# A change to a kernel

A Trainium2 kernel in raw Bass. Each change is traced through the code before it is run; then its result is given, and at the end why.

## The inputs

From the reference program:

~~~python
D_MODEL = 2048
BATCH = 1
SEQ = 256
DEPTH = 1
DEC_BATCH = 8
DEC_SEQ = 4
PAST_LEN = 2048
PAGE_SIZE = 128
N_META = 16
ATTN_WIDTH = D_MODEL // 2
N_HEADS = 8
HEAD_DIM = ATTN_WIDTH // N_HEADS
N_KV_HEADS = 4
ROT_DIM = HEAD_DIM // 4
N_IDX_HEADS = 8
IDX_DIM = 64
IDX_ROT_DIM = IDX_DIM // 4
TOPK_MAX = 256
POOL_WIDTH = D_MODEL - ATTN_WIDTH
POOL_WINDOWS = (2, 4, 8, 16)
POOL_GROUP = POOL_WIDTH // len(POOL_WINDOWS)
POOL_CTX = max(POOL_WINDOWS) - 1
MIX_WIDTH = ATTN_WIDTH + POOL_WIDTH
D_FF = 5632
CONV_WIDTH = 3
ROPE_THETA = 500000.0
Q_BLOCK = 128
LN_EPS = 1e-5
DEEPNORM_ALPHA = (2.0 * DEPTH) ** 0.25
DEEPNORM_BETA = (8.0 * DEPTH) ** -0.25
IN_SIZES = (N_HEADS * HEAD_DIM, N_KV_HEADS * HEAD_DIM, N_KV_HEADS * HEAD_DIM,
            N_IDX_HEADS * IDX_DIM, IDX_DIM, N_IDX_HEADS, POOL_WIDTH)
IN_WIDTH = sum(IN_SIZES)
IN_OFFSETS = tuple(int(o) for o in np.cumsum(IN_SIZES)[:-1])
kernel_name = "hymba_dsa_pool_convffn_deepnorm_step"
~~~

The reference program's inputs, by name, type and shape:

~~~text
x_prompt: float32 [1, 256, 2048]
x_sample: float32 [8, 4, 2048]
cache_k: float32 [1, 160, 128, 4, 128]
cache_v: float32 [1, 160, 128, 4, 128]
cache_idx_k: float32 [1, 160, 128, 64]
state_pool: float32 [1, 8, 15, 1024]
state_conv: float32 [1, 8, 2, 11264]
page_table: int32 [8, 16]
meta_tokens: float32 [16, 2048]
w_in: float32 [1, 2048, 3656]
w_pool: float32 [1, 4, 256, 256]
pool_scale: float32 [1, 1024]
w_out: float32 [1, 2048, 2048]
ln1_g: float32 [1, 2048]
ln1_b: float32 [1, 2048]
w_up: float32 [1, 2048, 11264]
conv_w: float32 [1, 3, 11264]
conv_b: float32 [1, 11264]
w_down: float32 [1, 5632, 2048]
ln2_g: float32 [1, 2048]
ln2_b: float32 [1, 2048]
~~~

## The kernel

This version passes the check below. Parts that the changes do not touch are left out, as marked.

~~~python
import numpy as np
import concourse.bass as bass
from concourse import mybir
from contextlib import ExitStack
D = 2048
META, SEQ, DB, DQ = 16, 256, 8, 4
TP = META + SEQ
TS = DB * DQ
T = TP + TS
NH, KVH, HD = 8, 4, 128
IH, ID = 8, 64
PAST, PAGE = 2048, 128
NPG = PAST // PAGE
NPAGES = DB * NPG
NPHYS = NPAGES + NPAGES // 4
TOPK_P = min(256, SEQ // 4)
# ... lines 17 to 22 left out
ALPHA = 2.0 ** 0.25
SCALE = HD ** -0.5
NEG = float(np.finfo(np.float32).min)
FAR = 1.0e30
KB = D // 128
FB = DFF // 128
CK, CW = 2, 512
RING = 3
IKW = ID + IH
IQ0, IK0, Q0 = 0, 8, 10
KS, PS, VS = 26, 34, 50
MO, AO = 58, 74
# ... lines 35 to 39 left out
SL_IQ, SL_Q, SL_K, SL_P, SL_V, SL_M, SL_A, SL_UP = 0, 1, 3, 4, 6, 7, 11, 15
SL_DN = SL_UP + NUP
M0 = META - 2
# ... lines 43 to 50 stand in the diff
P_EXT = CTX + TP + DB * (CTX + DQ)
PS0 = CTX + TP
P_OUT = PS0 - CTX
# ... lines 54 to 64 stand in the diff
    return n % RING
def loads(n):
    return n // RING + 1
def key_page(j):
# ... lines 69 to 78 stand in the diff
          ident_c, e8_c, sel_c, new_c, rope_c, count_c,
          yT, kT_out, vT_out, ikT_out, pT_out, cT_out):
    f32, f32r, i32 = mybir.dt.float32, mybir.dt.float32r, mybir.dt.int32
    ALU, ACT, AX = mybir.AluOpType, mybir.ActivationFunctionType, mybir.AxisListType
# ... lines 83 to 87 left out
    def put(name, shape, dt=f32, where=None):
        if where is None:
            where = region(4 * int(np.prod(shape[1:])))
        return nc.alloc_sbuf_tensor_at(name, shape, dt, offset=where)
    xr = region(2 * KB * T * 4)
    x_hi = put("x_hi", [128, KB, T], f32r, xr)
# ... lines 94 to 100 stand in the diff
    w_lo = put("w_lo", [128, RING, CK * CW], f32r)
    ident = put("ident", [128, 128])
# ... lines 103 to 119 left out
    spread = put("spread", [128, 2, 128])
# ... lines 121 to 128 left out
    r2 = region(KB * T * 4)
# ... lines 130 to 136 stand in the diff
    pooled = put("pooled", [128, 8, T], f32, r3)
# ... lines 138 to 140 left out
    r4 = region(8 * P_EXT * 4)
    iq_t = put("iq_t", [128, 4, T], f32, r4)
# ... lines 143 to 149 stand in the diff
    o_sb = put("o_sb", [128, 2, 512], f32, r5)
    o_new = put("o_new", [128, 2, 512], f32, r5 + 4096)
    o_mix = put("o_mix", [128, 2, 128], f32, r5 + 8192)
    ln_a = put("ln_a", [128, 9, NQ], f32, r5)
    q_t = put("q_t", [128, NH, T])
    q_pad = put("q_pad", [128, DB, NH, 16])
    q_new = put("q_new", [128, 2, NH, 16])
    stat = put("stat", [128, 18])
# ... lines 158 to 163 left out
    v_tok = put("v_tok", [128, 3, 512])
    sc = put("sc", [128, SEG])
# ... lines 166 to 168 left out
    pick = put("pick", [128, KVH, 44], f32, r7)
# ... lines 170 to 186 left out
    with ExitStack() as ctx:
        G = ctx.enter_context(nc.psum_tensor("G", [128, 4, 512], f32))
        A = ctx.enter_context(nc.psum_tensor("A", [128, 4, 512], f32))
        def sem(name):
            return ctx.enter_context(nc.semaphore(name))
        raw_in = [sem(f"raw_in{r}") for r in range(RING)]
# ... lines 193 to 200 stand in the diff
        hi_done, lo_done, chunk_used = sem("hi_done"), sem("lo_done"), sem("chunk_used")
        tile_done, g_free = sem("tile_done"), sem("g_free")
        preset = sem("preset")
        ik_kept, ik_roped, ik_twice = sem("ik_kept"), sem("ik_roped"), sem("ik_twice")
        iq_roped, iq_packed = sem("iq_roped"), sem("iq_packed")
        iw_turned, wtok_kept, wsel_kept = sem("iw_turned"), sem("wtok_kept"), sem("wsel_kept")
        s_raw, s_relu, s_sum, s_kept, s_new = sem("s_raw"), sem("s_relu"), sem("s_sum"), sem("s_kept"), sem("s_new")
        p_raw, p_relu, p_acc, p_causal = sem("p_raw"), sem("p_relu"), sem("p_acc"), sem("p_causal")
        counted, totalled, matrices = sem("counted"), sem("totalled"), sem("matrices")
        q_roped, k_roped, v_turned, v_kept = sem("q_roped"), sem("k_roped"), sem("v_turned"), sem("v_kept")
# ... lines 211 to 217 stand in the diff
        s_top, s_exp, s_rsum, picked = sem("s_top"), sem("s_exp"), sem("s_rsum"), sem("picked")
        pt_t, pt_act, pt_dve = sem("pt_t"), sem("pt_act"), sem("pt_dve")
        pn_t, pn_kept, on_done, on_kept = sem("pn_t"), sem("pn_kept"), sem("on_done"), sem("on_kept")
        v_used, o_kept, o_read, mix_kept = sem("v_used"), sem("o_kept"), sem("o_read"), sem("mix_kept")
        sa_t, sa_hi, sa_lo = sem("sa_t"), sem("sa_hi"), sem("sa_lo")
        shift_mm, shift_kept, shifted, prepared = sem("shift_mm"), sem("shift_kept"), sem("shifted"), sem("prepared")
# ... lines 224 to 233 left out
        def wait_tile(eng, s, j, last):
            if j < 3:
                eng.wait_ge(tile_done, 3 * s + j + 1)
            else:
                eng.wait_ge(chunk_used, last + 1)
        def samples(ap, width, lo, n):
            return ap.rearrange("p (b w) -> p b w", w=width)[:, :, lo:lo + n]
        def page_numbers(engine, first):
            return nc.values_load_multi_w_load_instructions(pt_sb[0:1, first:first + UNIT], engines=[engine],
# ... lines 243 to 278 stand in the diff
                if n < IK0:
# ... lines 280 to 316 left out
            for n in range(RING, KS + RING):
                load_chunk(n)
                if n < 19 and (n - RING) % 4 != 3:
                    b, j = groups.pop(0)
                    for i, r in enumerate(page_numbers(SPE, NPG * b + 8 * j + 4)):
                        sp.dma_start(ik_b[64 * j:64 * j + 64, b, i, :],
                                     ik_cache[bass.ds(r, 1)].rearrange("a p n -> p (a n)")).then_inc(ik_in[1], 16)
                if n == 20:
                    for dst, src in ((ln1_sb[:], ln1), (ln2_sb[:], ln2), (psc[:], pool_scale), (cnt[:], count_c)):
# ... lines 326 to 335 stand in the diff
                    sp.wait_ge(p_acc, IH)
                    sp.wait_ge(p_raw, IH)
                    sp.wait_ge(iq_packed, 4)
                    sp.dma_start(p_ext[:], pool_ctx).then_inc(ctx_in, 16)
# ... lines 340 to 366 stand in the diff
                load_chunk(n)
            sp.wait_ge(x1_lo, KB)
# ... lines 369 to 384 left out
        def _(pe):
# ... lines 386 to 500 left out
                pe.matmul(A[:, 3, 0:1], matrix[:], sel_k[:, 0:1], start=True, stop=True).then_inc(totalled, 1)
# ... lines 502 to 507 stand in the diff
                if w == 4:
# ... lines 509 to 518 stand in the diff
            def spread_mask(k, bank):
                c = k % 4
                pe.matmul(A[:, bank, :], spread[32 * c:32 * c + 32, k // 4, :], sc[32 * c:32 * c + 32, 0:512],
                          start=True, stop=True).then_inc(mask_rep, 1)
            def pool_map(g):
                pe.wait_ge(windowed, 2 * g + 2)
                for e in range(2):
                    for c in range(2):
                        mm = pe.matmul(A[:, 2 + e, 0:NQ], wp_sb[:, g, c, 128 * e:128 * e + 128],
                                       pooled[:, 2 * g + c, M0:T], start=c == 0, stop=c == 1)
                    mm.then_inc(pool_mm, 1)
            for i in range(32):
# ... lines 531 to 545 left out
                if i == 20:
                    pe.wait_ge(k_roped, KVH)
                    pe.wait_ge(q_padded, DB + 1)
                    for g in range(2):
                        for h in range(KVH):
                            mm = pe.matmul(A[32 * h:32 * h + 32, 2, TS * g:TS * g + TS],
# ... lines 552 to 588 stand in the diff
                                   start=True, stop=True)
                mm.then_inc(pa_s, 1)
            def prompt_turn(n):
# ... lines 592 to 597 stand in the diff
                pe.matmul(A[64:128, 1, 258:362], prob[0:104, 440:504], ident[0:104, 0:104],
                          start=True, stop=True).then_inc(pa_t, 1)
            def prompt_apply(n):
# ... lines 601 to 610 left out
                pe.matmul(out[:, 154:258], v_tok[0:104, 1, h:h + 128], prob_t[0:104, 362:466], start=False, stop=False)
                pe.wait_ge(pa_part, n + 1)
# ... lines 613 to 621 stand in the diff
                            mm = pe.transpose(out, v_t[:, h, t0:t0 + n], ident[:])
# ... lines 623 to 652 stand in the diff
                for h in range(KVH):
                    mm = pe.matmul(A[32 * h:32 * h + 32, 3, 128 * g:128 * g + 128], pick[:, h, o:o + 32],
                                   o_sb[:, b % 2, 128 * h:128 * h + 128], start=b % 4 == 0, stop=False)
                mm.then_inc(o_read, 1)
                if b % 4 == 3:
                    for h in range(KVH):
                        mm = pe.matmul(A[32 * h:32 * h + 32, 3, 128 * g:128 * g + 128], ident[:, 32 * h:32 * h + 32],
                                       o_new[:, g, 128 * h:128 * h + 128], start=False, stop=True)
                    mm.then_inc(o_read, 1)
# ... lines 662 to 710 stand in the diff
# ... lines 711 to 713 left out
                fill(3 * n + 1)
# ... lines 715 to 721 stand in the diff
# ... lines 722 to 799 left out
        def _(pool):
# ... lines 801 to 815 left out
            for i, (t0, n, keys, col) in enumerate(PQ):
# ... lines 817 to 822 stand in the diff
                    pool.tensor_tensor(z[:, k], z[:, k], tmp[:, 0], ALU.subtract).then_inc(centred, 1)
            centre(z1[:, :, M0:T], ln_a, CENTRE[0], 0)
            pool.wait_ge(x1_lo, KB)
# ... lines 826 to 850 left out
        def _(act):
# ... lines 852 to 855 left out
            def hi(n):
                c = slot_of(n)
                width = 8 * IKW if IK0 <= n < Q0 else CK * CW
                act.wait_ge(raw_in[c], 16 * loads(n))
                if n >= RING:
                    act.wait_ge(chunk_used, n - RING + 1)
                act.activation(w_hi[:, c, 0:width], raw[:, c, 0:width], ACT.Copy).then_inc(hi_done, 1)
# ... lines 863 to 921 left out
            def keep_p(s, m0, last):
                for j in range(4):
# ... lines 924 to 927 left out
                    act.activation(samples(p_ext[:, m0 + j, PS0:P_EXT], CTX + DQ, CTX, DQ),
                                   G[:, j, TP:T].rearrange("p (b q) -> p b q", q=DQ), ACT.Copy).then_inc(g_free, 1)
            def keep_scores(b):
# ... lines 931 to 944 stand in the diff
# ... lines 945 to 967 left out
                if i == 20:
                    act.wait_ge(new_done, 1)
                    act.activation(s_all[:, :, PAST:PAST + TS], A[:, 2, 0:2 * TS].rearrange("p (g t) -> p g t", g=2),
# ... lines 971 to 1001 stand in the diff
            def keep_mix(g):
                act.wait_ge(o_read, 5 * (g + 1))
# ... lines 1004 to 1023 stand in the diff
# ... lines 1024 to 1135 left out
        def _(dve):
            own = [0]
            def then(ins):
                own[0] += 1
                ins.then_inc(dve_own, 1)
                dve.wait_ge(dve_own, own[0])
# ... lines 1142 to 1147 left out
            def lo(n):
                c = slot_of(n)
                width = 8 * IKW if IK0 <= n < Q0 else CK * CW
                dve.wait_ge(hi_done, n + 1)
                dve.tensor_tensor(w_lo[:, c, 0:width], raw[:, c, 0:width], w_hi[:, c, 0:width].bitcast(f32),
                                  ALU.subtract).then_inc(lo_done, 1)
# ... lines 1154 to 1262 left out
            def prompt_top(i, rounds):
                _, n, keys, col = PQ[i]
                last = TOPK_P // 8 - 1
                src, buf = p_score[0:n, col:col + keys], p_work[0:n, 0:keys]
                dve.wait_ge(p_causal, 3)
                top_rounds(src, buf, rounds, last)
                if last in rounds:
                    top_mask(src, buf, TOPK_P)
# ... lines 1271 to 1292 left out
                then(dve.tensor_tensor(cand[:].bitcast(i32), cand[:].bitcast(i32), flip_i[:], ALU.bitwise_xor))
# ... lines 1294 to 1303 stand in the diff
                    dve.scalar_tensor_tensor(out=m_lo[:, m, M0:T], in0=A[:, 2 + m % 2, 0:NQ], scalar=psc[:, m:m + 1],
                                             in1=m_hi[:, m, M0:T].bitcast(f32), op0=ALU.mult,
                                             op1=ALU.subtract).then_inc(m_split, 1)
            for i in range(32):
# ... lines 1308 to 1344 left out
                if i == 20:
# ... lines 1346 to 1356 left out
                    dve.wait_ge(k_roped, KVH)
                    dve.wait_ge(late_in, 64)
                if i == 21:
# ... lines 1360 to 1415 stand in the diff
                    dve.wait_ge(pa_t, n)
# ... lines 1417 to 1423 left out
                for i, (t0, rows, keys, col) in enumerate(PQ):
# ... lines 1425 to 1451 stand in the diff
                fill(3 * n + 1)
# ... lines 1453 to 1469 left out
            def norm(z, tmp, blocks, round_, split):
# ... lines 1471 to 1483 left out
                for k in range(KB + 1):
# ... lines 1485 to 1490 left out
                    if split and k:
                        dve.wait_ge(x1_hi, k)
                        dve.tensor_tensor(x_lo[:, k - 1, M0:T], z[:, k - 1], x_hi[:, k - 1, M0:T].bitcast(f32),
                                          ALU.subtract).then_inc(x1_lo, 1)
                        if k >= 4 and k % 2 == 0:
# ... lines 1496 to 1505 stand in the diff
                    unshift(z1q, ln_a, 0)
# ... lines 1507 to 1509 left out
                if f % 4 == 1:
                    s = (f - AO) // 4
# ... lines 1512 to 1521 stand in the diff
            for i in range(NUP):
# ... lines 1523 to 1584 left out
    ident = np.eye(128, dtype=f)
# ... lines 1586 to 1628 left out
    ident, e8, sel, new, rope, count = constants()
    ins = dict(
        xT=by_channel(x).reshape(128, KB * T), w_iq=chunks(wi[:, iq])[0],
        w_ik=np.ascontiguousarray(wi[:, ik].reshape(KB, 128, IKW).transpose(1, 0, 2)).reshape(128, 2, 8 * IKW),
        w_in=chunks(np.concatenate([wi[:, q], wi[:, k], wi[:, v], wi[:, p]], 1)),
        w_out=chunks(a["w_out"][0]), w_up=chunks(a["w_up"][0][:, order]), w_down=chunks(a["w_down"][0]),
        kT_cache=np.ascontiguousarray(a["cache_k"][0].transpose(0, 3, 2, 1)).reshape(NPHYS, 128, 512),
        v_cache=np.ascontiguousarray(a["cache_v"][0]).reshape(NPHYS, 128, 512),
# ... lines 1637 to 1665 left out
~~~

## The check

Each version is built for the chip and then run in the instruction-level simulator with its race detector on. The run must end, and the outputs must be finite and agree with the reference within bounds. A version can fail by a data race, a semaphore race, a deadlock, NaN or inf, wrong values, a read of memory that it has not written, or a refusal by the build. The simulator fills memory that was never written with NaN and refuses most reads of bytes that still belong to an earlier tile.

## Change 1, to the kernel above

~~~diff
--- before.py
+++ after.py
@@ -43,8 +43,7 @@
 NQ = T - M0
 NY = T - META
 PT = TP - M0
-KR = 8
-VX, VR = 10, 16
+KR, VR, VP = 16, 16, 6
 NSTEP, UNIT = 8, 4
 SEG = 544
 NSEG = 4 * SEG
@@ -54,11 +53,11 @@
 U_EXT = PT + DB * (2 + DQ) + 4
 UO = PT + DB * (2 + DQ) - 2
 PQ = ((14, 50, 64, 0), (64, 104, 168, 64), (168, 104, 272, 232))
-FILL = {0: (61, ()), 1: (62, ()), 2: (63, ()), 3: (64, ()), 4: (65, ()), 5: (66, (0, 1)), 6: (None, (2, 3)),
-        7: (67, ()), 8: (None, (4, 5)), 9: (None, (6, 7)), 10: (68, (8, 9)), 11: (None, (10, 11)), 12: (69, ()),
-        13: (None, (12, 13)), 14: (None, (14, 15)), 15: (None, (16, 17)), 16: (70, ()), 17: (None, (18, 19)),
-        18: (None, (20, 21)), 19: (None, (22, 23)), 20: (71, (24, 25)), 21: (None, (26, 27)),
-        22: (None, (28, 29)), 23: (None, (30, 31))}
+TURN = ((58, (0, 1)), (59, (2, 3)), (60, (4, 5)), (61, (6, 7)), (62, ()))
+FILL = {0: (63, (8,)), 1: (None, (9,)), 2: (None, (10,)), 3: (64, (11,)), 4: (None, (12,)), 5: (None, (13,)),
+        6: (65, (14,)), 7: (None, (15,)), 8: (None, (16,)), 9: (66, (17,)), 10: (None, (18,)), 11: (67, (19,)),
+        12: (68, (20,)), 13: (None, (21,)), 14: (None, (22,)), 15: (69, (23,)), 16: (None, (24,)), 17: (None, (25,)),
+        18: (70, (26,)), 19: (None, (27,)), 20: (None, (28,)), 21: (71, (29, 30)), 22: (None, (31,)), 23: (None, ())}
 CENTRE = (range(1, KB), tuple(k for k in range(1, KB) if k not in (2, 5, 8, 11, 14)))
 SUMS = {(2, 0): 0, (2, 3): 1, (3, 2): 2}
 def slot_of(n):
@@ -69,10 +68,10 @@
     step, b, i = j // 16, j // UNIT % 4, j % UNIT
     return NPG * (4 * (step // 4) + b) + 4 * (step % 4) + i
 def units_after(i):
-    twice = (21, 23, 25, 27)
-    if i < 4:
+    twice = (12, 15, 18, 21, 24, 27)
+    if i < 3 or i == 7 or i > 29:
         return range(0)
-    first = i - 4 + sum(d < i for d in twice)
+    first = i - 3 - (i > 7) + sum(d < i for d in twice)
     return range(first, first + 1 + (i in twice))
 def layer(nc, xT, w_iq, w_ik, w_in, w_out, w_up, w_down, kT_cache, v_cache, ik_cache, pages,
           pool_ctx, conv_ctx, w_pool, pool_scale, ln1, ln2, conv_p,
@@ -94,7 +93,8 @@
     x_lo = put("x_lo", [128, KB, T], f32r, xr + KB * T * 4)
     p_tok = put("p_tok", [128, 2, 4, NPG, 32], f32, xr)
     p_new = put("p_new", [128, 2, 128], f32, xr + 2 * NPG * 512)
-    v_ring_x = put("v_ring_x", [128, VX, 512], f32, xr + 2 * NPG * 512 + 1024)
+    v_ring_x = put("v_ring_x", [128, VR - VP, 512], f32, xr + 2 * NPG * 512 + 1024)
+    x_b = put("x_b", [128, KB, T], f32, xr)
     ln_b = put("ln_b", [128, 9, NY], f32, xr)
     raw = put("raw", [128, RING, CK * CW])
     w_hi = put("w_hi", [128, RING, CK * CW], f32r)
@@ -130,7 +130,7 @@
     relu_s = put("relu_s", [128, 2, 2, 512], f32, r2)
     rope_i = put("rope_i", [128, 2, T], f32, r2 + 8192)
     iw_t = put("iw_t", [IH, T], f32, r2 + 8192 + 2432)
-    k_ring = put("k_ring", [128, KR, 512], f32, r2)
+    k_ring = put("k_ring", [128, KR, 512], f32, r2 + 4 * KB * T - 2048 * KR)
     z1 = put("z1", [128, KB, T], f32, r2)
     r3 = region(2 * 8 * T * 4)
     ik_a = put("ik_a", [128, DB, 4, PAGE], f32, r3)
@@ -143,7 +143,7 @@
     iq_s = put("iq_s", [128, TS, IH], f32, r4 + 4864)
     relu_p = put("relu_p", [128, 4, 440], f32, r4 + 4864 + 1024)
     p_ext = put("p_ext", [128, 8, P_EXT], f32, r4)
-    v_ring_p = put("v_ring_p", [128, VR - VX, 512], f32, r4)
+    v_ring_p = put("v_ring_p", [128, VP, 512], f32, r4)
     r5 = region(2 * (PAST + TS) * 4)
     ik_b = put("ik_b", [128, DB, 4, PAGE], f32, r5)
     s_all = put("s_all", [128, 2, PAST + TS], f32, r5)
@@ -193,8 +193,9 @@
         x_in = [sem(f"x_in{c}") for c in range(8)]
         consts_in, late_in, pages_in, ctx_in = sem("consts_in"), sem("late_in"), sem("pages_in"), sem("ctx_in")
         ik_in = [sem("ik_in_a"), sem("ik_in_b"), sem("ik_in_b2")]
-        k_in = [sem(f"k_in{r}") for r in range(KR)]
-        v_in = [sem(f"v_in{r}") for r in range(VR)]
+        k_in = [sem(f"k_in{r}") for r in range(KR // UNIT)]
+        v_first = [sem("v_first0"), sem("v_first1")]
+        v_in = [sem(f"v_in{r}") for r in range(VR // UNIT)]
         x_again, pool_in, conv_in = sem("x_again"), sem("pool_in"), sem("conv_in")
         rows_out, v_out, p_out = sem("rows_out"), sem("v_out"), sem("p_out")
         x_high, x_low = sem("x_high"), sem("x_low")
@@ -211,7 +212,7 @@
         qk_kept, k_used = sem("qk_kept"), sem("k_used")
         new_done, new_kept = sem("new_done"), sem("new_kept")
         windowed, pool_mm, m_high, m_split = sem("windowed"), sem("pool_mm"), sem("m_high"), sem("m_split")
-        s_masked = sem("s_masked")
+        s_masked, new_rep, x_added = sem("s_masked"), sem("new_rep"), sem("x_added")
         pa_s, pa_m, pa_e, pa_n = sem("pa_s"), sem("pa_m"), sem("pa_e"), sem("pa_n")
         pa_part, pa_t, pa_tk, pa_o, pa_hi, pa_lo = sem("pa_part"), sem("pa_t"), sem("pa_tk"), sem("pa_o"), sem("pa_hi"), sem("pa_lo")
         q_padded, mask_rep, mask_added, new_added = sem("q_padded"), sem("mask_rep"), sem("mask_added"), sem("new_added")
@@ -243,36 +244,37 @@
                                                             min_val=0, max_val=NPHYS - 1)[1]
         def load_key_unit(eng, kind, u):
             if u == 0:
+                eng.wait_ge(x_low, 8)
+            if 1 <= u < 4:
                 eng.wait_ge(s_sum, 10)
                 eng.wait_ge(wsel_kept, 2)
                 eng.wait_ge(iq_roped, 4)
                 eng.wait_ge(ik_roped, 1)
-            if u == 1:
-                eng.wait_ge(s_sum, 10)
-                eng.wait_ge(wsel_kept, 2)
-                eng.wait_ge(iq_roped, 4)
-                eng.wait_ge(ik_roped, 1)
-            if u >= 2:
-                eng.wait_ge(k_used, u - 1)
+            if u >= 4:
+                eng.wait_ge(k_used, u - 3)
             for i, r in enumerate(page_numbers(kind, key_page(UNIT * u))):
-                slot = (UNIT * u + i) % KR
-                eng.dma_start(k_ring[:, slot, :],
-                              kT_cache[bass.ds(r, 1)].rearrange("a p n -> p (a n)")).then_inc(k_in[slot], 16)
-        def value_slot(slot):
-            return v_ring_x[:, slot, :] if slot < VX else v_ring_p[:, slot - VX, :]
+                eng.dma_start(k_ring[:, UNIT * (u % 4) + i, :],
+                              kT_cache[bass.ds(r, 1)].rearrange("a p n -> p (a n)")).then_inc(k_in[u % 4], 16)
+        def value_slot(u, i):
+            if u < 2:
+                return k_ring[:, KR // 2 + UNIT * u + i, :]
+            slot = UNIT * ((u - 2) % 4) + i
+            return v_ring_p[:, slot, :] if slot < VP else v_ring_x[:, slot - VP, :]
+        def value_landed(u):
+            return v_first[u] if u < 2 else v_in[(u - 2) % 4]
         def load_value_unit(eng, kind, u):
             if u < 2:
-                eng.wait_ge(chunk_used, MO)
+                eng.wait_ge(k_used, 31 + u)
             if u in (2, 3):
-                eng.wait_ge(chunk_used, MO)
                 eng.wait_ge(windowed, 8)
                 eng.wait_ge(p_out, 16)
-            if u >= 4:
+            if 3 <= u < 6:
+                eng.wait_ge(chunk_used, MO)
+            if u >= 6:
                 eng.wait_ge(v_used, u - 3)
             for i, r in enumerate(page_numbers(kind, UNIT * u)):
-                slot = (UNIT * u + i) % VR
-                eng.dma_start(value_slot(slot),
-                              v_cache[bass.ds(r, 1)].rearrange("a p n -> p (a n)")).then_inc(v_in[slot], 16)
+                eng.dma_start(value_slot(u, i),
+                              v_cache[bass.ds(r, 1)].rearrange("a p n -> p (a n)")).then_inc(value_landed(u), 16)
         @block.sync
         def _(sp):
             def load_chunk(n):
@@ -326,10 +328,14 @@
                         sp.dma_start(dst, src).then_inc(late_in, 16)
                     sp.wait_ge(ik_twice, 1)
                     sp.dma_start(ikT_out, ik_d[0:ID, :]).then_inc(rows_out, 16)
+            load_key_unit(sp, SPE, 0)
             for i in range(32):
-                for u in units_after(i):
-                    load_key_unit(sp, SPE, u)
                 load_chunk(KS + RING + i)
+                if i < 3:
+                    load_key_unit(sp, SPE, i + 1)
+                for u in units_after(i - 1):
+                    if u + 4 < 32:
+                        load_key_unit(sp, SPE, u + 4)
                 if i == 8:
                     sp.dma_start(wp_sb[:], w_pool).then_inc(pool_in, 16)
                 if i == 9:
@@ -340,27 +346,34 @@
                 if i == 18:
                     sp.wait_ge(k_roped, KVH)
                     sp.dma_start(kT_out, k_t[:]).then_inc(rows_out, 16)
-                if i == 26:
+                if i == 25:
                     sp.wait_ge(g_free, 4 * (SL_P + 2))
                     sp.dma_start(pT_out, p_ext[:, :, P_OUT:P_EXT]).then_inc(p_out, 16)
-            load_value_unit(sp, SPE, 0)
-            load_value_unit(sp, SPE, 1)
-            sp.wait_ge(k_used, NPAGES // UNIT)
-            sp.dma_start(z1[:], xT.rearrange("p (k t) -> p k t", t=T)).then_inc(x_again, 16)
+                if i == 29:
+                    load_value_unit(sp, SPE, 0)
+                if i == 31:
+                    load_value_unit(sp, SPE, 2)
+            load_value_unit(sp, SPE, 4)
             load_chunk(61)
-            load_value_unit(sp, SPE, 2)
-            load_value_unit(sp, SPE, 3)
-            load_chunk(62)
             sp.wait_ge(g_free, 4 * (SL_V + 1))
             sp.dma_start(vT_out, v_t[:]).then_inc(v_out, 16)
-            load_chunk(63)
+            for f, units in TURN:
+                if f > 58:
+                    load_chunk(f + RING)
+                for u in units:
+                    if u > 1:
+                        if u % 2 == 0:
+                            load_value_unit(sp, SPE, u + 4)
             for i in range(3 * NH):
                 f, units = FILL[i]
                 if f is not None:
                     load_chunk(f + RING)
                 for u in units:
-                    if u + 4 < 32:
+                    if u + 4 < 32 and u % 2 == 0:
                         load_value_unit(sp, SPE, u + 4)
+            sp.wait_ge(v_used, 32)
+            sp.wait_ge(on_done, 2)
+            sp.dma_start(x_b[:], xT.rearrange("p (k t) -> p k t", t=T)).then_inc(x_again, 16)
             for n in range(75, UP0 + RING):
                 load_chunk(n)
             for n in range(UP0 + RING, UP0 + 8):
@@ -502,6 +515,7 @@
             def sample_scores(w):
                 step, u = w // 4, w % 4
                 b, slot = 4 * (step // 4) + u, UNIT * w % KR
+                bank = step % 2
                 if w == 0:
                     pe.wait_ge(q_padded, DB + 1)
                     pe.wait_ge(s_new, 1)
@@ -509,10 +523,9 @@
                     pe.wait_ge(p_relu, IH)
                 if step >= 2 and u == 0:
                     pe.wait_ge(qk_kept, step - 1)
-                for i in range(UNIT):
-                    pe.wait_ge(k_in[slot + i], 16 * (UNIT * w // KR + 1))
+                pe.wait_ge(k_in[w % 4], 16 * UNIT * (w // 4 + 1))
                 for h in range(KVH):
-                    mm = pe.matmul(A[32 * h:32 * h + 32, step % 2, :], q_pad[:, b, 2 * h:2 * h + 2, :],
+                    mm = pe.matmul(A[32 * h:32 * h + 32, bank, :], q_pad[:, b, 2 * h:2 * h + 2, :],
                                    k_ring[:, slot:slot + UNIT, 128 * h:128 * h + 128],
                                    start=u == 0, stop=u == 3)
                 mm.then_inc(k_used, 1)
@@ -552,37 +565,41 @@
                                            q_new[:, g, 2 * h:2 * h + 2, :], k_t[:, h, TP:T],
                                            start=True, stop=True)
                     mm.then_inc(new_done, 1)
+                if i == 21:
+                    pe.wait_ge(s_masked, 1)
+                    pe.wait_ge(new_kept, 1)
+                    spread_mask(0, 3)
+                    spread_mask(1, 2)
                 if i == 22:
-                    pe.wait_ge(s_masked, 1)
-                    spread_mask(0, 3)
-                    pe.wait_ge(new_kept, 1)
-                    spread_mask(1, 2)
-                if i == 23:
                     pe.wait_ge(mask_added, 1)
                     spread_mask(2, 3)
                     pe.wait_ge(mask_added, 2)
                     spread_mask(3, 2)
-                if i == 25:
+                if i == 23:
+                    pe.wait_ge(mask_added, 4)
+                    for g in range(2):
+                        mm = pe.matmul(A[:, 2, TS * g:TS * g + TS], spread[96:128, g, :], sc[96:128, 512:512 + TS],
+                                       start=True, stop=True)
+                    mm.then_inc(new_rep, 1)
+                    spread_mask(4, 3)
+                if i == 24:
+                    pe.wait_ge(new_added, 1)
                     pe.wait_ge(pool_in, 16)
-                    pe.wait_ge(mask_added, 4)
+                    spread_mask(5, 2)
+                if i == 26:
+                    pe.wait_ge(mask_added, 5)
+                    spread_mask(6, 3)
+                if i == 28:
+                    pe.wait_ge(mask_added, 7)
                     pool_map(0)
-                if i == 26:
-                    pe.wait_ge(m_split, 2)
-                    pool_map(1)
-                if i == 28:
-                    pe.wait_ge(m_split, 4)
-                    spread_mask(4, 2)
-                    spread_mask(5, 3)
                 if i == 29:
-                    pe.wait_ge(mask_added, 6)
-                    pool_map(2)
-                if i == 31:
-                    pe.wait_ge(m_split, 6)
-                    pool_map(3)
+                    pe.wait_ge(qk_kept, 7)
+                    spread_mask(7, 0)
+                if i >= 29:
+                    pe.wait_ge(m_split, 2 * (i - 28))
+                    pool_map(i - 28)
             def prompt_scores(n):
-                if n == 0:
-                    pe.wait_ge(qk_kept, NSTEP)
-                else:
+                if n:
                     pe.wait_ge(pa_lo, n)
                 for t0, rows, keys, col in PQ:
                     mm = pe.matmul(A[0:rows, 0, col:col + keys], q_t[:, n, t0:t0 + rows], k_t[:, n // 2, 0:keys],
@@ -592,6 +609,8 @@
                 pe.wait_ge(pa_n, n + 1)
                 if n:
                     pe.wait_ge(pa_tk, n)
+                else:
+                    pe.wait_ge(on_kept, 2)
                 for rows, r0, keys, o, col in ((50, 0, 64, 0, 0), (104, 0, 104, 64, 50), (104, 0, 64, 168, 258),
                                                (104, 0, 104, 232, 154), (104, 0, 104, 336, 362)):
                     pe.transpose(A[r0:r0 + keys, 1, col:col + rows], prob[0:rows, o:o + keys], ident[0:rows, 0:rows])
@@ -613,9 +632,11 @@
                 pe.matmul(out[:, 154:258], v_tok[64:128, 2, h:h + 128], prob_t[64:128, 258:362],
                           start=False, stop=True).then_inc(pa_o, 1)
             def value_turn(a):
+                if a:
+                    pe.wait_ge(v_kept, a)
                 for r0, t0, n in ((0, 0, 104),) if a == 0 else ((0, 104, 104),) if a == 1 else ((64, 208, 64), (0, 272, 32)):
                     for h in range(KVH):
-                        out = A[r0:r0 + n, (3, 2, 3)[a], 128 * h:128 * h + 128]
+                        out = A[r0:r0 + n, 3, 128 * h:128 * h + 128]
                         if r0:
                             mm = pe.matmul(out, v_t[:, h, t0:t0 + n], ident[:], start=True, stop=True)
                         else:
@@ -623,30 +644,46 @@
                 mm.then_inc(v_turned, 1)
             def probs_turn(k):
                 pe.wait_ge(s_exp, k // 4 + 1)
+                if k == 1:
+                    pe.wait_ge(qk_kept, NSTEP)
                 if k >= 2:
                     pe.wait_ge((pt_act, pt_dve)[k % 2], k // 2)
                 for i in range(4):
                     o = 512 * (k % 4) + 128 * i
-                    mm = pe.transpose(A[:, 2 + k % 2, 128 * i:128 * i + 128], s_all[:, k // 4, o:o + 128], ident[:])
+                    mm = pe.transpose(A[:, k % 2, 128 * i:128 * i + 128], s_all[:, k // 4, o:o + 128], ident[:])
                 mm.then_inc(pt_t, 1)
+            def new_probs():
+                pe.wait_ge(pt_act, 4)
+                for g in range(2):
+                    mm = pe.transpose(A[0:TS, 0, 128 * g:128 * g + 128], s_all[:, g, PAST:PAST + TS], ident[:])
+                mm.then_inc(pn_t, 1)
             def new_values(g):
-                pe.matmul(A[:, 3, :], p_new[0:TS, g, :], v_tok[0:TS, 2, :], start=True, stop=True).then_inc(on_done, 1)
+                if g == 0:
+                    pe.wait_ge(pn_kept, 1)
+                    pe.wait_ge(pt_dve, 4)
+                    pe.wait_ge(v_kept, 4)
+                else:
+                    pe.wait_ge(on_kept, 1)
+                pe.matmul(A[:, 1, :], p_new[0:TS, g, :], v_tok[0:TS, 2, :], start=True, stop=True).then_inc(on_done, 1)
             def sample_apply(w):
                 b, u = w // 4, w % 4
+                if w == 0:
+                    pe.wait_ge(m_split, 8)
                 if u == 0 and b:
                     pe.wait_ge(o_kept, b)
+                pe.wait_ge((pt_act, pt_dve)[u % 2], 2 * (b // 4) + u // 2 + 1)
+                pe.wait_ge(value_landed(w), 16 * UNIT * (1 if w < 2 else (w - 2) // 4 + 1))
                 for i in range(UNIT):
-                    j = UNIT * w + i
-                    slot = j % VR
-                    pe.wait_ge(v_in[slot], 16 * (j // VR + 1))
                     mm = pe.matmul(A[32 * i:32 * i + 32, 2, :], p_tok[:, b // 4, b % 4, UNIT * u + i, :],
-                                   value_slot(slot), start=u == 0, stop=u == 3)
+                                   value_slot(w, i), start=u == 0, stop=u == 3)
                 mm.then_inc(v_used, 1)
             def sample_gather(b):
                 g, o = b // 4, 12 - 4 * (b % 4)
                 pe.wait_ge(o_kept, b + 1)
                 if b == 0:
                     pe.wait_ge(picked, 1)
+                    pe.wait_ge(v_kept, 4)
+                if b == 3:
                     pe.wait_ge(on_kept, 2)
                 if b == 4:
                     pe.wait_ge(mix_kept, 1)
@@ -662,49 +699,32 @@
             def m_chunk(n):
                 c = (n - MO) % 4
                 chunk(n, SL_M + (n - MO) // 4, 8 + CK * c, 8, KB - 1, mix_parts, NQ)
-            pe.wait_ge(m_split, 7)
-            spread_mask(6, 2)
-            pe.wait_ge(m_split, 8)
-            spread_mask(7, 3)
-            m_chunk(58)
-            pe.wait_ge(mask_added, 7)
-            for g in range(2):
-                mm = pe.matmul(A[:, 2, TS * g:TS * g + TS], spread[96:128, g, :], sc[96:128, 512:512 + TS],
-                               start=True, stop=True)
-            mm.then_inc(mask_rep, 1)
-            pe.wait_ge(mask_added, 8)
-            pe.wait_ge(g_free, 4 * (SL_V + 1))
-            value_turn(0)
-            m_chunk(59)
-            pe.wait_ge(new_added, 1)
-            value_turn(1)
-            pe.wait_ge(v_kept, 1)
-            value_turn(2)
-            m_chunk(60)
-            def fill(i):
-                f, units = FILL[i]
-                done = [w for w in FILL[i - 1][1] if w % 4 == 3] if i else []
-                for w in done:
-                    sample_gather(w // 4)
-                if f is not None:
-                    m_chunk(f)
-                if i == 0:
-                    pe.wait_ge(v_kept, 4)
+            for i, (f, units) in enumerate(TURN):
                 if i < 4:
                     probs_turn(2 * i)
                     probs_turn(2 * i + 1)
                 if i == 4:
-                    pe.wait_ge(pt_act, 4)
-                    for g in range(2):
-                        mm = pe.transpose(A[0:TS, 2, 128 * g:128 * g + 128], s_all[:, g, PAST:PAST + TS], ident[:])
-                    mm.then_inc(pn_t, 1)
-                if i == 5:
-                    pe.wait_ge(pn_kept, 1)
-                    pe.wait_ge(pt_dve, 4)
                     new_values(0)
-                if i == 6:
-                    pe.wait_ge(on_kept, 1)
+                m_chunk(f)
+                if i == 0:
+                    pe.wait_ge(g_free, 4 * (SL_V + 1))
+                if i < 3:
+                    value_turn(i)
+                if i == 3:
+                    new_probs()
+                    sample_gather(0)
+                if i == 4:
                     new_values(1)
+                    sample_gather(1)
+                for w in units:
+                    sample_apply(w)
+            def fill(i):
+                f, units = FILL[i]
+                done = [w for w in FILL[i - 1][1] if w % 4 == 3] if i else []
+                if f is not None:
+                    m_chunk(f)
+                for w in done:
+                    sample_gather(w // 4)
                 for w in units:
                     sample_apply(w)
             for n in range(NH):
@@ -715,7 +735,6 @@
                 prompt_apply(n)
                 fill(3 * n + 2)
             m_chunk(72)
-            sample_gather(7)
             m_chunk(73)
             pe.wait_ge(mix_kept, 2)
             pe.wait_ge(o_kept, DB)
@@ -817,6 +836,8 @@
                 view = p_score[0:n, col:col + keys]
                 pool.affine_select(out=view, in_=view, pattern=[[-1, keys]], compare_op=ALU.is_ge,
                                    fill=NEG if i else -FAR, base=t0, channel_multiplier=1).then_inc(p_causal, 1)
+            for u in range(1, 32, 2):
+                load_value_unit(pool, PL, u)
             def centre(z, tmp, blocks, round_):
                 pool.wait_ge(mean_kept, round_ + 1)
                 for k in blocks:
@@ -931,14 +952,20 @@
                 act.wait_ge(k_used, 4 * (b + 1))
                 act.activation(s_all[:, b // 4, 512 * (b % 4):512 * (b % 4) + 512], A[:, b % 2, :],
                                ACT.Copy).then_inc(qk_kept, 1)
+            def keep_exp(g):
+                act.wait_ge(s_top, g + 1)
+                act.activation(s_all[:, g, :], s_all[:, g, :], ACT.Exp, bias=stat[:, 12 + g:13 + g], scale=SCALE,
+                               accum_out=stat[:, 14 + g:15 + g]).then_inc(s_exp, 1)
             def keep_map(g):
+                if g == 0:
+                    act.wait_ge(k_used, 30)
                 for m in (2 * g, 2 * g + 1):
                     act.wait_ge(pool_mm, m + 1)
                     act.activation(m_hi[:, m, M0:T], A[:, 2 + m % 2, 0:NQ], ACT.Copy, scale=psc[:, m:m + 1]).then_inc(m_high, 1)
             for i in range(32):
                 hi(KS + 2 + i)
                 last = KS + i
-                if i == 3:
+                if i == 2:
                     act.wait_ge(q_roped, NH)
                     act.activation(q_new[:], q_t[:, :, TP:T].rearrange("p m (g c) -> p g m c", g=2),
                                    ACT.Copy).then_inc(q_padded, 1)
@@ -971,31 +998,30 @@
                                    ACT.Copy).then_inc(new_kept, 1)
                 if i == 24:
                     act.wait_ge(late_in, 64)
-                if i in (25, 26):
-                    keep_map(i - 25)
-                if i in (29, 31):
-                    keep_map((i - 25) // 2)
+                if i == 25:
+                    keep_exp(0)
+                if i == 30:
+                    keep_exp(1)
+                if i >= 28:
+                    keep_map(i - 28)
             def keep_v(a):
                 for r0, n in ((0, 104),) if a < 2 else ((64, 64), (0, 32)):
                     act.wait_ge(v_turned, a + 1)
-                    act.activation(v_tok[r0:r0 + n, a, :], A[r0:r0 + n, (3, 2, 3)[a], :], ACT.Copy).then_inc(v_kept, 1)
-            hi(60)
-            hi(61)
-            keep_v(0)
-            for g in range(2):
-                act.wait_ge(s_top, 1)
-                act.activation(s_all[:, g, :], s_all[:, g, :], ACT.Exp, bias=stat[:, 12 + g:13 + g], scale=SCALE,
-                               accum_out=stat[:, 14 + g:15 + g]).then_inc(s_exp, 1)
-            keep_v(1)
-            keep_v(2)
-            hi(62)
+                    act.activation(v_tok[r0:r0 + n, a, :], A[r0:r0 + n, 3, :], ACT.Copy).then_inc(v_kept, 1)
             def keep_probs(k):
                 act.wait_ge(pt_t, k + 1)
+                if k == 0:
+                    act.wait_ge(chunk_used, MO)
                 act.activation(p_tok[:, k // 4, :, k % 4 * 4:k % 4 * 4 + 4].rearrange("p b g (m q) -> p b (g m) q", q=DQ),
-                               A[:, 2 + k % 2, :].rearrange("p (x b q) -> p b x q", b=4, q=DQ),
+                               A[:, k % 2, :].rearrange("p (x b q) -> p b x q", b=4, q=DQ),
                                ACT.Copy).then_inc(pt_act, 1)
+            def keep_new(g):
+                act.wait_ge(on_done, g + 1)
+                act.activation(o_new[:, g, :], A[:, 1, :], ACT.Copy).then_inc(on_kept, 1)
             def keep_sample(b):
                 act.wait_ge(v_used, 4 * (b + 1))
+                if b == 0:
+                    act.wait_ge(pt_t, 4)
                 if b >= 2:
                     act.wait_ge(o_read, b - 1 + (b - 2) // 4)
                 act.activation(o_sb[:, b % 2, :], A[:, 2, :], ACT.Copy).then_inc(o_kept, 1)
@@ -1004,20 +1030,28 @@
                 act.wait_ge(s_rsum, 1)
                 act.activation(o_mix[:, g, :], A[:, 3, 128 * g:128 * g + 128], ACT.Copy,
                                scale=stat[:, 16 + g:17 + g]).then_inc(mix_kept, 1)
+            for i, (f, units) in enumerate(TURN):
+                if i < 4:
+                    keep_probs(2 * i)
+                if i == 4:
+                    keep_new(0)
+                hi(f + 2)
+                if i < 3:
+                    keep_v(i)
+                if i == 3:
+                    act.wait_ge(pn_t, 1)
+                    act.activation(p_new[0:TS].rearrange("p g t -> p (g t)"), A[0:TS, 0, 0:256], ACT.Copy).then_inc(pn_kept, 1)
+                if i == 4:
+                    keep_new(1)
+                for w in units:
+                    if w % 4 == 3:
+                        keep_sample(w // 4)
             def fill(i):
                 f, units = FILL[i]
                 if f is not None:
                     hi(f + 2)
                 if i and 15 in FILL[i - 1][1]:
                     keep_mix(0)
-                if i < 4:
-                    keep_probs(2 * i)
-                if i == 4:
-                    act.wait_ge(pn_t, 1)
-                    act.activation(p_new[0:TS].rearrange("p g t -> p (g t)"), A[0:TS, 2, 0:256], ACT.Copy).then_inc(pn_kept, 1)
-                if i in (5, 6):
-                    act.wait_ge(on_done, i - 4)
-                    act.activation(o_new[:, i - 5, :], A[:, 3, :], ACT.Copy).then_inc(on_kept, 1)
                 for w in units:
                     if w % 4 == 3:
                         keep_sample(w // 4)
@@ -1294,10 +1328,31 @@
             def mask_add(k):
                 dve.wait_ge(mask_rep, k + 1)
                 dve.wait_ge(qk_kept, k + 1)
-                g, o = k // 4, 512 * (k % 4)
+                g, o, bank = k // 4, 512 * (k % 4), (3, 2, 3, 2, 3, 2, 3, 0)[k]
                 part = s_all[:, g, o:o + 512]
-                dve.tensor_tensor_reduce(part, A[:, (3, 2, 3, 2, 2, 3, 2, 3)[k], :], part, 1.0, NEG, ALU.add, ALU.max,
+                dve.tensor_tensor_reduce(part, A[:, bank, :], part, 1.0, NEG, ALU.add, ALU.max,
                                          stat[:, 5 * g + k % 4:5 * g + k % 4 + 1]).then_inc(mask_added, 1)
+            def new_add():
+                dve.wait_ge(new_rep, 1)
+                for g in range(2):
+                    part = s_all[:, g, PAST:PAST + TS]
+                    ins = dve.tensor_tensor_reduce(part, A[:, 2, TS * g:TS * g + TS], part, 1.0, NEG, ALU.add, ALU.max,
+                                                   stat[:, 5 * g + 4:5 * g + 5])
+                    if g == 0:
+                        then(ins)
+                ins.then_inc(new_added, 1)
+                dve.wait_ge(new_added, 1)
+            def row_top(g):
+                dve.wait_ge(mask_added, 4 * g + 4)
+                then(dve.tensor_reduce(stat[:, 10 + g:11 + g], stat[:, 5 * g:5 * g + 5], AX.X, ALU.max))
+                dve.tensor_scalar(stat[:, 12 + g:13 + g], stat[:, 10 + g:11 + g], -SCALE, None, ALU.mult).then_inc(s_top, 1)
+            def keep_m(s, last):
+                for j in range(4):
+                    k = 4 * (s - SL_M) + j
+                    wait_tile(dve, s, j, last)
+                    if k == 0:
+                        dve.wait_ge(v_used, 2)
+                    dve.tensor_copy(z1[:, k, M0:T], G[:, j, 0:NQ]).then_inc(g_free, 1)
             def map_rest(g):
                 for m in (2 * g, 2 * g + 1):
                     dve.wait_ge(m_high, m + 1)
@@ -1360,56 +1415,64 @@
                     windows(0)
                     windows(1)
                 if i == 22:
+                    windows(2)
                     mask_add(0)
                     mask_add(1)
-                    windows(2)
                 if i == 23:
                     mask_add(2)
                     mask_add(3)
                     windows(3)
-                if 24 <= i < 28:
-                    windows(i - 20)
-                if i in (25, 26):
-                    map_rest(i - 25)
+                if i == 24:
+                    new_add()
+                    mask_add(4)
+                    row_top(0)
+                    windows(4)
+                if i == 25:
+                    mask_add(5)
+                    windows(5)
+                if i == 26:
+                    windows(6)
                 if i == 27:
+                    mask_add(6)
+                    windows(7)
+                if i == 28:
+                    map_rest(0)
                     prompt_top(1, range(0, 3))
-                if i == 28:
-                    mask_add(4)
-                    mask_add(5)
-                    prompt_top(1, range(3, 8))
                 if i == 29:
+                    map_rest(1)
+                    prompt_top(1, range(3, 6))
+                if i == 30:
+                    mask_add(7)
+                    row_top(1)
                     map_rest(2)
-                    prompt_top(2, range(0, 4))
-                if i == 30:
-                    prompt_top(2, range(4, 8))
+                    prompt_top(1, range(6, 8))
                 if i == 31:
                     map_rest(3)
-            lo(60)
-            mask_add(6)
-            mask_add(7)
-            lo(61)
-            dve.wait_ge(mask_rep, NSTEP + 1)
-            dve.wait_ge(new_kept, 1)
-            for g in range(2):
-                part = s_all[:, g, PAST:PAST + TS]
-                ins = dve.tensor_tensor_reduce(part, A[:, 2, TS * g:TS * g + TS], part, 1.0, NEG, ALU.add, ALU.max,
-                                               stat[:, 5 * g + 4:5 * g + 5])
-                if g == 0:
-                    then(ins)
-            ins.then_inc(new_added, 1)
-            dve.wait_ge(new_added, 1)
-            dve.wait_ge(mask_added, NSTEP)
-            then(dve.tensor_reduce(stat[:, 10:12], stat[:, 0:10].rearrange("p (g c) -> p g c", g=2), AX.X, ALU.max))
-            dve.tensor_scalar(stat[:, 12:14], stat[:, 10:12], -SCALE, None, ALU.mult).then_inc(s_top, 1)
-            then(dve.memset(pick[:], 0.0))
-            for r in range(2):
-                then(dve.tensor_reduce(pick[:, :, 12 + 16 * r:16 + 16 * r],
-                                       ident[:].rearrange("p (j h r q) -> p r h q j", j=4, h=KVH, r=2)[:, r],
-                                       AX.X, ALU.add))
-            dve.nop().then_inc(picked, 1)
+            def keep_probs(k):
+                dve.wait_ge(pt_t, k + 1)
+                dve.tensor_copy(p_tok[:, k // 4, :, k % 4 * 4:k % 4 * 4 + 4].rearrange("p b g (m q) -> p b (g m) q", q=DQ),
+                                A[:, 1, :].rearrange("p (x b q) -> p b x q", b=4, q=DQ)).then_inc(pt_dve, 1)
+            for i, (f, units) in enumerate(TURN):
+                if i == 0:
+                    dve.wait_ge(chunk_used, MO)
+                if i < 4:
+                    keep_probs(2 * i + 1)
+                lo(f + 2)
+                if f % 4 == 1:
+                    keep_m(SL_M + (f - MO) // 4, f)
+                if i < 2:
+                    prompt_top(2, range(4 * i, 4 * i + 4))
+                if i == 2:
+                    dve.wait_ge(s_exp, 2)
+                    dve.reciprocal(stat[:, 16:18], stat[:, 14:16]).then_inc(s_rsum, 1)
+                    then(dve.memset(pick[:], 0.0))
+                    for r in range(2):
+                        then(dve.tensor_reduce(pick[:, :, 12 + 16 * r:16 + 16 * r],
+                                               ident[:].rearrange("p (j h r q) -> p r h q j", j=4, h=KVH, r=2)[:, r],
+                                               AX.X, ALU.add))
+                    dve.nop().then_inc(picked, 1)
             dve.wait_ge(v_turned, 3)
             dve.wait_ge(v_out, 16)
-            lo(62)
             def prompt_soft(n):
                 dve.wait_ge(pa_s, n + 1)
                 if n:
@@ -1425,27 +1488,12 @@
                     ins = dve.tensor_scalar(prob[0:rows, col:col + keys], prob[0:rows, col:col + keys],
                                             tiny[0:rows, 9 + i:10 + i], None, ALU.mult)
                 ins.then_inc(pa_n, 1)
-            def keep_m(s, last):
-                for j in range(4):
-                    k = 4 * (s - SL_M) + j
-                    wait_tile(dve, s, j, last)
-                    dve.wait_ge(x_again, 16)
-                    dve.scalar_tensor_tensor(out=z1[:, k, M0:T], in0=z1[:, k, M0:T], scalar=ALPHA, in1=G[:, j, 0:NQ],
-                                             op0=ALU.mult, op1=ALU.add).then_inc(g_free, 1)
             def fill(i):
                 f, _ = FILL[i]
                 if f is not None:
                     lo(f + 2)
                     if f % 4 == 1:
                         keep_m(SL_M + (f - MO) // 4, f)
-                if i < 4:
-                    k = 2 * i + 1
-                    dve.wait_ge(pt_t, k + 1)
-                    dve.tensor_copy(p_tok[:, k // 4, :, k % 4 * 4:k % 4 * 4 + 4].rearrange("p b g (m q) -> p b (g m) q", q=DQ),
-                                    A[:, 3, :].rearrange("p (x b q) -> p b x q", b=4, q=DQ)).then_inc(pt_dve, 1)
-                if i == 4:
-                    dve.wait_ge(s_exp, 2)
-                    dve.reciprocal(stat[:, 16:18], stat[:, 14:16]).then_inc(s_rsum, 1)
             for n in range(NH):
                 prompt_soft(n)
                 fill(3 * n)
@@ -1496,10 +1544,27 @@
                             lo(UP0 + k // 2)
             def unshift_partial(k):
                 dve.wait_ge(shift_kept, 1)
+                dve.wait_ge(x_added, k + 1)
+                dve.tensor_tensor(z1q[:, k], z1q[:, k], ln_a[:, 0], ALU.subtract).then_inc(prepared, 1)
+            def add_x(k):
+                dve.wait_ge(x_again, 16)
                 dve.wait_ge(g_free, 4 * SL_A)
-                dve.tensor_tensor(z1q[:, k], z1q[:, k], ln_a[:, 0], ALU.subtract).then_inc(prepared, 1)
+                dve.scalar_tensor_tensor(out=z1q[:, k], in0=x_b[:, k, M0:T], scalar=ALPHA, in1=z1q[:, k],
+                                         op0=ALU.mult, op1=ALU.add).then_inc(x_added, 1)
             for f in range(AO, UP0):
                 lo(f + 2)
+                if f in (AO + 1, AO + 2):
+                    for k in range(2 * (f - AO) - 2, 2 * (f - AO)):
+                        add_x(k)
+                if f == AO + 4:
+                    for k in range(4, 8):
+                        add_x(k)
+                if f == AO + 6:
+                    for k in range(8, 12):
+                        add_x(k)
+                if f == AO + 9:
+                    for k in range(12, 16):
+                        add_x(k)
                 if f == AO + 5:
                     for k in range(4, 8):
                         unshift_partial(k)
@@ -1512,10 +1577,9 @@
                     for j in range(4):
                         k = 4 * s + j
                         wait_tile(dve, SL_A + s, j, f)
+                        dve.wait_ge(x_added, k + 1)
                         if s:
                             dve.wait_ge(prepared, k - 3)
-                        else:
-                            dve.wait_ge(g_free, 4 * SL_A)
                         dve.tensor_tensor(z1q[:, k], G[:, j, 0:NQ], z1q[:, k], ALU.add).then_inc(g_free, 1)
             dve.wait_ge(g_free, 4 * SL_UP)
             norm(z1q, ln_a, CENTRE[0], 0, True)
~~~

### Trace

1. Hunks in order.
- Constants: `KR, VR, VP = 16, 16, 6`; new `TURN`, new `FILL`.
- `units_after`: new schedule of the 32 score units.
- `v_ring_x` has 10 slots in xr; new `x_b` covers the first half of xr.
- `k_ring` has 16 slots at `r2 + 4*KB*T - 2048*KR`; `v_ring_p` has 6 slots in r4.
- `k_in` and `v_in` become one semaphore per unit of four pages; new `v_first`, `new_rep`, `x_added`.
- `load_key_unit`, `value_slot`, `load_value_unit`: new slots and waits; value units 0 and 1 land in `k_ring` slots 8 to 15.
- SP: keys four units ahead, even value units, `x_b` load after `v_used` 32.
- PE: masks, `pool_map`, `value_turn` (bank 3), `probs_turn` (banks 0/1), `new_values` (bank 1), `TURN` loop.
- Pool: odd value units.
- ACT: `keep_exp`, `keep_map`, `keep_new`, `TURN` loop.
- DVE: `mask_add`, `new_add`, `row_top`, `keep_m` as a copy into `z1`, `add_x`.

2. Layout. T = 304, r2 = 4·16·304 = 19456 bytes, ring = 32768, so `k_ring` starts at r2 − 13312. Slots 0 to 5 and half of slot 6 lie below r2, in `spread` or the tiles of lines 121 to 128, which are left out. Unit 0 (slots 0 to 3) waits only `x_low` 8, so what it overwrites cannot be named. Slots 8 to 15 are r2+3072 to r2+19456, inside `z1`. `v_ring_x`: 16384 + 1024 + 20480 = 37888 ≤ 38912. `v_ring_p`: 12288 bytes; the old size was also 6 slots.

3. `units_after`: i=3→0, 6→3, 7→none, 8→4, 11→7, 12→8,9, 15→12,13, 27→28,29, 28→30, 29→31. All 32 units are issued. At trip i SP loads u+4 for `units_after(i-1)`, waiting `k_used` u+1, the read of the same slots. `k_in[w % 4]` reaches 64·(w//4+1) with four DMAs a round, and the next round waits on `k_used`, which follows that wait. The counts close.

4. Value units 0 and 1. Unit 0 overwrites slots 8 to 11, last read by key unit 30, and waits `k_used` 31. Unit 1 overwrites slots 12 to 15, read by key unit 31, and waits 32. `keep_m` at k=0 waits `v_used` 2 before the first `z1` write, which covers both value reads and all key reads.

5. Ring units. Unit 2: slots 0 to 3 in `v_ring_p`, after `windowed` 8 and `p_out` 16. Unit 3: slots 4,5 in `v_ring_p`, 6,7 in xr, with both sets of waits. Units 4 and 5: xr, after `chunk_used` 58. Unit u ≥ 6 reuses the slots of u−4, which needs `v_used` u−3, as written. `value_landed(6)` is `v_in[0]`, waited at 64·2. SP issues 0, 2, 4, then 6, 8, 10 in `TURN`, then 12 to 30 in `FILL`; Pool issues the odd units.

6. Is there a cycle? In `TURN` SP loads chunk 62 then unit 6 (`v_used` 3, PE i=1, needing only chunks up to 59), chunk 63 then unit 8, chunk 64 then unit 10. ACT's `hi(f+2)` needs chunk f+2, which SP issued a trip earlier. PE `probs_turn(2)` waits `pt_act` 1, done at the top of ACT i=0. `value_turn(1)` waits `v_kept` 1 from ACT i=0. `new_values(0)` waits `pn_kept` from ACT i=3, which follows `keep_sample(0)` (`v_used` 4, i=1). PE i=3 `sample_gather(0)` waits `picked` from DVE i=2, which precedes DVE's `keep_m` at f=61. `sample_gather(1)` waits `o_kept` 2, ACT's last act of i=3. `keep_map(0)` at i=28 waits `k_used` 30, given at PE i=27. No cycle shows in the printed lines.

7. Bank 2 in the 32-trip loop. i=20 `new_done`; i=21 `spread_mask(1, 2)` after `new_kept`; i=22 mask 3 after `mask_added` 2; i=23 after 4; i=24 mask 5 after `new_added`; `pool_map(0)` after `mask_added` 7; later maps after `m_split`; `sample_apply(0)` after `m_split` 8. Each write follows its predecessor's reader.

8. Bank 3. Masks 0, 2, 4, 6 wait `s_masked`, `mask_added` 1, 4, 5. `value_turn(0)` writes bank 3 at `TURN` i=0 after `g_free` 28 only. The last readers are `keep_map(3)` on ACT and `map_rest(3)` on DVE, m=7, bank `2 + m % 2` = 3. The `m_split` 8 wait sits in `sample_apply(0)`, which PE issues after `value_turn(0)`. Does something earlier cover it? `probs_turn(0)` waits `s_exp` 1, `probs_turn(1)` also `qk_kept` 8: both earlier ACT work. `g_free` 28 comes from the V keeper at i=31 (last chunk 57), whose lines are left out; on ACT it stands in lines 945 to 967, before `keep_map(3)` in the trip.

9. `m_chunk(58)` precedes `value_turn(0)` and needs `lo(58)`. ACT issues `hi(KS + 2 + i)`, so `hi(58)` is at i=30 and `hi(59)` at the top of i=31; the old DVE tail began with `lo(60)`, the same pace. So `lo(58)` belongs to DVE i=30, before `map_rest(3)`. Nothing printed orders `map_rest(3)`'s read of `A[:, 3, 0:NQ]` against `value_turn(0)`'s write of `A[0:104, 3, :]`. The removed block had `pe.wait_ge(m_split, 8)` before `spread_mask(7, 3)`, ahead of the old `value_turn(0)`. A G-tile wait inside `chunk` (left out) concerns `g_free` values of earlier slabs, which `map_rest` does not raise. The Trainium skill's page "PSUM — Partial Sum Buffer" states that two engines on one bank and quadrant at once collide.

10. Banks 0 and 1. `spread_mask(7, 0)` waits `qk_kept` 7. `probs_turn(0)` then writes bank 0, read by `mask_add(7)` at DVE i=30, and waits `s_exp` 1 only, raised at ACT i=25. PE's `m_split` 6 wait at i=31 needs `map_rest(2)`, issued on DVE after `mask_add(7)` and after `row_top(1)`, whose `dve.wait_ge(mask_added, 8)` closes it. `prompt_scores(0)` writes bank 0 after `new_values(0)` waited `pn_kept`. `prompt_turn(0)` waits `on_kept` 2.

11. Gathers. `sample_gather(0)` writes `A[:, 3, 0:128]` after `v_kept` 4. Gather 7 now runs in `fill(23)`, since 31 is in `FILL[22]`. `keep_sample(1)` overwrites nothing unread; `keep_sample(0)` writes `o_sb` over `s_all` group 0 after `pt_t` 4. `keep_new(0)` follows `on_done`, after all turns.

12. `x_b` covers xr bytes 0 to 19456: `p_tok`, `p_new` and the first slot of `v_ring_x`, guarded by `v_used` 32 and `on_done` 2. `add_x` waits `x_again` and `g_free` 44; `x_added` reaches k+1 before each use (4 at AO+2, 8 at AO+4, 12 at AO+6, 16 at AO+9), all on DVE in program order before the waits.

13. Weighing. Counts, rings and waits close. The gap of step 9 does not depend on timing: the bank-3 write of `value_turn(0)` has no semaphore path from m=7's readers, unless the unprinted `g_free` 28 increment follows them. The ring start below r2 is a second, unresolved risk. The forecast is a data race on PSUM bank 3.

Verdict before the run: it fails with a data race (chance of passing: 35 in 100).

### Result

The version failed with a data race.

~~~text
PsumBankConflict: PSUM bank conflict (core 0): PE WRITE(A) and the earlier Activation READ(A) both use PSUM bank 7, partitions 0-31, and nothing orders them: the earlier instruction is Activation instruction #158 and engine PE is only synchronized with Activation instructions through #156.
Prior Instruction I-17248 : ACT Activation wait:S[pool_mm]>=8 out=[dt.float32r@m_hi_82_set+2142:[[2432, 128], [1, 290]]] in=[dt.float32@A_set+1536:[[2048, 128], [1, 290]], 0, dt.float32@psc_63_set+7:[[8, 128], [1, 1]], 0] func=ActivationFunctionType.Copy  update:S[m_high]++1
Current Instruction I-6294 :  PE Matmult wait:S[g_free]>=28 out=[dt.float32@A_set+1536:[[2048, 104], [1, 128]]] in=[dt.float32@ident_59_set:[[128, 128], [1, 128]], dt.float32@v_t_110_set:[[1216, 128], [1, 104]]] start_tensor_calc=True stop_tensor_calc=True is_transpose=True tile_size=(128, 128) tile_position=(0, 0) 
~~~

## Trying a fix

Step 9 found this. The message's Activation READ is `keep_map(3)`, m=7, `pool_mm` 8, `A_set+1536`; the PE WRITE is `value_turn(0)` at the same offset after `g_free` 28. PE is synchronized through #156, the read is #158. `m_split` 8 must precede the write.

~~~diff
--- before.py
+++ after.py
@@ -709,4 +709,5 @@
                 if i == 0:
                     pe.wait_ge(g_free, 4 * (SL_V + 1))
+                    pe.wait_ge(m_split, 8)
                 if i < 3:
                     value_turn(i)
~~~

`map_rest(3)` waits `m_high` 8 and gives `m_split` 8, so the new wait covers both the ACT and the DVE readers of bank 3. Their last producer, `pool_map(3)`, is issued earlier on PE, and DVE reaches `map_rest(3)` before its `TURN` loop, so no cycle appears. The remaining risk is a second fault in the `TURN` or `FILL` trips, the `x_b` additions or a left-out line, which the first stop hid. Chance of passing: 77 in 100.

The patched version passed the check.

The run confirms that the wait for `m_split` 8 before `value_turn(0)` closes the conflict and adds no deadlock; the patched version was not run on a chip. It cures the fault. It gives up only an overlap of `value_turn(0)` with the last map readers, which the shared bank forbids. The older `m_split` 8 wait in `sample_apply(0)` is now redundant and harmless. The printed lines show no other place to mend.

## Why change 1 failed

The Trainium skill's page "PSUM — Partial Sum Buffer" gives the rule: two engines must not use one bank and quadrant unordered. Before the change, PE waited for `m_split` 8 ahead of `spread_mask(7, 3)`, then for `mask_added` 8 ahead of `value_turn(0)`. If the two accesses overlap on a chip, PSUM_COLLISION is raised and the reader mostly gets wrong data (not run).

The trace in hindsight. Steps 8 and 9 decided it. Step 9 followed DVE's `map_rest(3)`; the message names step 8's other reader, ACT's `keep_map(3)`. Step 8 placed the `g_free` 28 increment, and step 9 placed `lo(58)`, by inference from left-out lines. The message settles step 13's proviso for ACT: what PE had waited for did not reach that read. Step 2's doubt, `k_ring` starting 13312 bytes below r2, rested on left-out lines; the patched version keeps that layout, and the simulator raised nothing there.

To carry over. When a change moves a semaphore wait or reassigns PSUM banks in raw Bass, list the last ScalarE and VectorE accesses to each bank and quadrant and check that a wait covering them, directly or through other waits, stands in program order before the next TensorE write to that bank and quadrant, not only before a later one.
